# A change to a kernel

A Trainium2 kernel in Tile. Each change is traced through the code before it is run; then its result is given, and at the end why.

## The inputs

From the reference program:

~~~python
D_MODEL = 2048
BATCH = 1
SEQ = 512
DEPTH = 1
N_META = 16
BLOCK = 128
N_PAD = BLOCK - N_META
WINDOW = 128
ATT_HEADS = 16
ATT_KV_HEADS = 4
ATT_GROUP = ATT_HEADS // ATT_KV_HEADS
ATT_HEAD_DIM = D_MODEL // 32
ATT_WIDTH = ATT_HEADS * ATT_HEAD_DIM
ATT_KV_WIDTH = ATT_KV_HEADS * ATT_HEAD_DIM
ML_HEADS = 4
ML_V_DIM = D_MODEL // 8
ML_QK_DIM = ML_V_DIM // 2
ML_WIDTH = ML_HEADS * ML_V_DIM
ML_QK_WIDTH = ML_HEADS * ML_QK_DIM
CONV_WIDTH = 4
GATE_SOFTCAP = 15.0
IN_SIZES = (ATT_WIDTH, ATT_KV_WIDTH, ATT_KV_WIDTH,
            ML_QK_WIDTH, ML_QK_WIDTH, ML_WIDTH,
            ML_WIDTH, ML_HEADS, ML_HEADS)
IN_COLS = sum(IN_SIZES)
MIX_WIDTH = ATT_WIDTH + ML_WIDTH
D_FF = 4 * D_MODEL
N_BUCKETS = 32
MAX_DISTANCE = 128
EPS = 1e-6
NEG = -1e30
kernel_name = "hymba_swa_sink_mlstm_sqrelu"
_drawn_inputs = setup_inputs
def setup_inputs(seed: int = 0) -> dict:
    key = jax.random.key(seed)
    ks = jax.random.split(key, 16)
    f32 = jnp.float32
    nrm = lambda k, shape, s: jax.random.normal(k, shape, f32) * s
    return {
        "x": nrm(ks[0], (BATCH, SEQ, D_MODEL), 1.0),
        "meta_tokens": nrm(ks[1], (N_META, D_MODEL), 1.0),
        "w_in": nrm(ks[2], (DEPTH, D_MODEL, IN_COLS), D_MODEL ** -0.5),
        "conv_w": nrm(ks[3], (DEPTH, CONV_WIDTH, 2 * ML_QK_WIDTH), CONV_WIDTH ** -0.5),
        "conv_b": nrm(ks[4], (DEPTH, 2 * ML_QK_WIDTH), 0.01),
        "b_igate": nrm(ks[5], (DEPTH, ML_HEADS), 0.1),
        "b_fgate": jnp.linspace(3.0, 6.0, ML_HEADS, dtype=f32)[None] + nrm(ks[6], (DEPTH, ML_HEADS), 0.1),
        "attn_sinks": nrm(ks[7], (DEPTH, ATT_HEADS), 0.5),
        "rel_bias": nrm(ks[8], (N_BUCKETS, ATT_HEADS), 0.5),
        "mh_norm": 1.0 + nrm(ks[9], (DEPTH, ML_WIDTH), 0.02),
        "w_out": nrm(ks[10], (DEPTH, MIX_WIDTH, D_MODEL), MIX_WIDTH ** -0.5),
        "norm_mix": 1.0 + nrm(ks[11], (DEPTH, D_MODEL), 0.02),
        "norm_mlp": 1.0 + nrm(ks[12], (DEPTH, D_MODEL), 0.02),
        "w_up": nrm(ks[13], (DEPTH, D_MODEL, D_FF), D_MODEL ** -0.5),
        "w_down": nrm(ks[14], (DEPTH, D_FF, D_MODEL), D_FF ** -0.5),
        "norm_final": 1.0 + nrm(ks[15], (D_MODEL,), 0.02),
    }
def setup_inputs(seed=0):
    import zlib
    import numpy as np
    out = dict(_drawn_inputs(seed))
    spreads = {}
    factors = {'conv_b': 64.0,
     'b_igate': 25.133,
     'attn_sinks': 185.72,
     'mh_norm': 64.652,
     'norm_mix': 4.198,
     'norm_mlp': 10.885,
     'norm_final': 20.753}
    for name, (base, spread) in spreads.items():
        noise = np.random.default_rng([zlib.crc32(name.encode()), seed]).standard_normal(out[name].shape)
        drawn = base * np.exp(spread * noise) if base else spread * noise
        out[name] = __import__('jax').numpy.asarray(drawn.astype(out[name].dtype))
    for name, factor in factors.items():
        out[name] = (out[name] * factor).astype(out[name].dtype)
    return out
~~~

## The kernel

This version passes the check below. Parts that the changes do not touch are left out, as marked.

~~~python
import math
from contextlib import ExitStack
import numpy as np
import concourse.bass as bass
import concourse.tile as tile
from concourse import mybir
from concourse._compat import with_exitstack
F32 = mybir.dt.float32
F32R = mybir.dt.float32r
AF = mybir.ActivationFunctionType
ALU = mybir.AluOpType
PSUM = bass.MemoryType.PSUM
DRAM = bass.MemoryType.DRAM
P = 128
D = 2048
KT = D // P
SEQ = 512
NB = SEQ // P
META = 16
TOK = META + SEQ
HALF = TOK // 2
HEADS = 16
KV = 4
GRP = 4
HD = 64
MH = 4
MV = 256
FF = 8192
NBUCKET = 32
MAXDIST = 128
EPS = 1e-6
NEG = -1e30
NA0 = 4
WARM = 5
QB = 2
NQ = FF // P // 2
HTOK = SEQ // 2
NS_ = 3
MAN = {mybir.EngineType.PE}
ORDER = (0, 1, 3, 4, 6, 5, 2)
VL = 384
VM = 144
Q0, K0, V0, MQ0, MK0, MV0, MO0, G0 = 0, 1024, 1280, 1536, 2048, 2560, 3584, 4608
C_GMIX, C_GMLP, C_MH, C_CW, C_CB, C_SINK, C_GB, C_II = 0, 16, 32, 40, 72, 80, 96, 104
C_ID, C_TRI, C_MASK, C_ONE = 112, 240, 368, 496
C_N = 624
def q_columns():
    cols = []
    for ct in range(8):
        p, g = divmod(ct, GRP)
        for half in range(2):
            h = (2 * p + half) * GRP + g
            cols += list(range(h * HD, (h + 1) * HD))
    return np.array(cols)
def distance_onehot():
    exact = NBUCKET // 2
# ... lines 57 to 70 left out
def hybrid_layer(ctx, tc, io, out):
    nc = tc.nc
    pe, act, dve, pool, sync = nc.tensor, nc.scalar, nc.vector, nc.gpsimd, nc.sync
    cpool = ctx.enter_context(tc.tile_pool(name="cpool", bufs=1))
    wpool = ctx.enter_context(tc.tile_pool(name="wpool", bufs=3))
    xpool = ctx.enter_context(tc.tile_pool(name="xpool", bufs=1))
    gps = ctx.enter_context(tc.tile_pool(name="gps", bufs=4, space=PSUM))
    aps = ctx.enter_context(tc.tile_pool(name="aps", bufs=4, space=PSUM))
    dpool = ctx.enter_context(tc.tile_pool(name="dpool", bufs=1, space=DRAM))
    def bank(shape=(P, 512)):
        return gps.tile(list(shape), F32, tag="g", name="g")
    def abank(shape=(P, 512)):
        return aps.tile(list(shape), F32, tag="a", name="a")
    def xslot(i, shape):
        return xpool.tile(list(shape), F32R, tag=f"s{i}", name=f"s{i}")
    cst = cpool.tile([P, C_N], F32, name="cst")
# ... lines 87 to 94 left out
    mhalf = cpool.tile([P, 8], F32, name="mhalf")
    pool.memset(mhalf[:], -0.5)
    def split(dst_hi, dst_lo, src):
        act.copy(dst_hi, src)
        dve.tensor_tensor(out=dst_lo, in0=src, in1=dst_hi.bitcast(F32), op=ALU.subtract)
    def raw_tile():
        return wpool.tile([P, 2048], F32, tag="raw", name="raw", bufs=2)
    def hi_lo():
        hi = wpool.tile([P, 1024], F32R, tag="whi", name="whi")
        lo = wpool.tile([P, 1024], F32R, tag="wlo", name="wlo")
        return hi, lo
    def units(src):
        raw = raw_tile()
        sync.dma_start(out=raw[:], in_=src)
        for u in range(2):
            hi, lo = hi_lo()
            split(hi[:], lo[:], raw[:, u * 1024 : (u + 1) * 1024])
            yield hi, lo
    def rsqrt_mean(ssq, n, name, width, eps=None):
        v = cpool.tile([P, width], F32, name=name)
        if eps is None:
            pool.tensor_scalar(out=v[:], in0=ssq, scalar1=1.0 / n, scalar2=EPS, op0=ALU.mult, op1=ALU.add)
        else:
            pool.tensor_scalar(out=v[:], in0=ssq, scalar1=1.0 / n, scalar2=None, op0=ALU.mult)
            pool.tensor_tensor(out=v[:], in0=v[:], in1=eps, op=ALU.add)
        pool.tensor_tensor(out=v[:], in0=v[:], in1=mhalf[:, :width], op=ALU.pow)
        return v
    b1 = ExitStack()
    bpool = b1.enter_context(tc.tile_pool(name="bpool", bufs=1))
    qa = [bpool.tile([P, GRP, SEQ], F32, name=f"qa{p}") for p in range(2)]
    mq = bpool.tile([P, MH, SEQ], F32, name="mq")
    mk = bpool.tile([P, MH, TOK], F32, name="mk")
    rbc = bpool.tile([P, TOK], F32, name="rbc")
    xh, xl = [None] * KT, [None] * KT
    wtile = iter(range(64))
    def gemm_wide(bank=bank):
        ps = [bank((P, HALF)) for _ in range(2)]
        for u, (hi, lo) in enumerate(units(io["w1"][next(wtile)])):
# ... lines 133 to 142 left out
    def gemm_real():
        ps = bank()
        for u, (hi, lo) in enumerate(units(io["w1"][next(wtile)])):
            for j in range(8):
                kt = 8 * u + j
                wh, wl = hi[:, j * P : (j + 1) * P], lo[:, j * P : (j + 1) * P]
                xhr, xlr = xh[kt][:, META:], xl[kt][:, META:]
                pe.matmul(ps[:], wh, xhr, start=kt == 0, stop=False)
                pe.matmul(ps[:], wh, xlr, start=False, stop=False)
                pe.matmul(ps[:], wl, xhr, start=False, stop=kt == KT - 1)
        return ps
    groups = [(0, 1), (1, 1)] + [(k, 2) for k in range(2, KT, 2)]
    with tc.tile_pool(name="a0", bufs=1) as a0:
        ps0 = [bank() for _ in range(NA0)]
        warm = a0.tile([P, 256], F32, name="warm", tag="dg")
        dve.memset(warm[:], 0.0)
        act.copy(mhalf[:, :1], mhalf[:, 1:2])
        for _ in range(WARM):
            pe.matmul(ps0[0][:, :256], warm[:, :P], warm[:], start=True, stop=True)
        ssq = cpool.tile([P, NB + 1], F32, name="ssq")
        pool.memset(ssq[:], 1.0)
        def square_sums(b):
            n = P if b < NB else META
            xt = a0.tile([P, D], F32, name="xtok", bufs=2)
            sync.dma_start(out=xt[:n], in_=io["x"][b * P : (b + 1) * P] if b < NB else io["meta"])
            act.activation(xt[:n], xt[:n], AF.Square, accum_out=ssq[:n, b : b + 1])
        for k0, kn in groups:
            xr = a0.tile([P, kn, TOK], F32, name=f"xr{k0}")
# ... lines 171 to 201 left out
        dg = a0.tile([P, NB + 1, P], F32, name="dg", tag="dg")
# ... lines 203 to 211 left out
        rb = a0.tile([P, HEADS], F32, name="rb")
# ... lines 213 to 215 left out
        oh = a0.tile([P, VL + VM], F32, name="oh")
        sync.dma_start(out=oh[:], in_=io["oh"])
        vec = a0.tile([HEADS, VL + VM], F32, name="vec")
# ... lines 219 to 222 left out
        vdram = dpool.tile([HEADS, VL + VM], F32, name="vdram")
        sync.dma_start(out=vdram[:], in_=vec[:])
    def evac_q(ps, ct):
        p, g = divmod(ct, GRP)
        dve.scalar_tensor_tensor(
            out=qa[p][:, g], in0=ps[:], scalar=HD**-0.5, in1=rbc[:, META:], op0=ALU.mult, op1=ALU.mult
        )
    for ct in range(NA0):
        evac_q(ps0[ct], ct)
    def scale_rows(dst, ps):
        for s in range(2):
            sl = slice(s * HALF, (s + 1) * HALF)
            dve.tensor_tensor(out=dst[:, sl], in0=ps[s][:], in1=rbc[:, sl], op=ALU.mult)
    attn = ExitStack()
    apool = attn.enter_context(tc.tile_pool(name="apool", bufs=1, reuse_waits="tile"))
    vtok = apool.tile([P, NB, KV * HD], F32, name="vtok")
    vm = apool.tile([P, GRP, P], F32, name="vm")
    kz = {}
    def k_tile(p, ps):
        ks = apool.tile([P, TOK], F32, name="ks", tag="kv_t", bufs=1)
        scale_rows(ks, ps)
        for half in range(2):
            own, other = slice(half * HD, half * HD + HD), slice((1 - half) * HD, (1 - half) * HD + HD)
            zh, zl = (apool.tile([P, 832], F32R, name=f"kz{half}{i}") for i in range(2))
# ... lines 247 to 257 left out
    def v_tile(p):
        ps = gemm_wide()
        vs = apool.tile([P, TOK], F32, name="vs", tag="kv_t", bufs=1)
        vx = apool.tile([P, GRP, P], F32, name="vx", tag="pt", bufs=4)
# ... lines 262 to 276 left out
    def load_bias(p):
        b0 = apool.tile([P, 2 * GRP, 144], F32, name="b0")
        bb = apool.tile([P, 2 * GRP, 272], F32, name="bb")
        h0 = 2 * p * GRP
        W = VL + VM
        base = vdram[:]
        def win(off, pstep, n):
            return bass.AP(
                tensor=base.tensor, offset=base.offset + h0 * W + off,
                ap=[[pstep, P], [W, 2 * GRP], [1, n]],
            )
# ... lines 288 to 292 left out
    def attend(p, n):
# ... lines 294 to 297 left out
        pm = apool.tile([P, 2, GRP, META], F32, name="pm")
        m0 = 0 if n == 0 else 2 * P
        for half in range(2):
            kv = 2 * p + half
            pr = apool.tile([P, GRP, width], F32, name="pr", tag="pr", bufs=2)
            st = apool.tile([P, 5, GRP], F32, name="st", tag="st", bufs=4)
            mx, mn, es, den, rec = (st[:, i] for i in range(5))
            own, other = slice(half * HD, half * HD + HD), slice((1 - half) * HD, (1 - half) * HD + HD)
            qs = apool.tile([P, GRP, P], F32R, name="qs", tag="qs", bufs=QB)
# ... lines 307 to 339 left out
        for half in range(2):
# ... lines 341 to 343 left out
            own_t = apool.tile([P, GRP, P], F32, name="pt", tag="pt", bufs=4)
# ... lines 345 to 347 left out
            else:
                prev_t = apool.tile([P, GRP, P], F32, name="pt", tag="pt", bufs=4)
# ... lines 350 to 353 left out
                pts.append((own_t, prev_t))
        def keys(i, first, last):
            for half in range(2):
                c = (2 * p + half) * HD
                pe.matmul(
                    o[half * HD : half * HD + HD], vtok[:, n - i, c : c + HD],
                    pts[half][i][:].rearrange("p a b -> p (a b)"), start=first, stop=last,
                )
        def meta_keys(last):
            t = abank((P, P))
            pe.transpose(t[:], pm[:].rearrange("p a b c -> p (a b c)"), ident)
            pt = apool.tile([P, P], F32, name="pt", tag="pt", bufs=4)
            act.copy(pt[:], t[:])
            for g in range(GRP):
                pe.matmul(
                    o[:, g * P : (g + 1) * P], vm[:, g], pt[:], start=False, stop=last and g == GRP - 1
                )
# ... lines 371 to 375 left out
    def conv_tile(c):
        ps = gemm_wide()
        r = bpool.tile([P, TOK + 3], F32, name="cr", tag="cr", bufs=2)
        y = bpool.tile([P, TOK], F32, name="cy", tag="cy", bufs=1)
# ... lines 380 to 401 left out
    NS = NB + 1
    gt = {}
    def gate_tile():
        gr = bpool.tile([P, KT * 8], F32, name="gr")
        gw = bpool.tile([P, KT, 16], F32R, name="gw")
# ... lines 407 to 410 left out
        ps = [bank((P, HALF)) for _ in range(2)]
# ... lines 412 to 418 left out
        g16 = bpool.tile([16, TOK], F32, name="g16", tag="cy", bufs=1)
# ... lines 420 to 427 left out
        G = bpool.tile([P, NS, 8], F32, name="G")
# ... lines 429 to 436 left out
        def small(name):
            return bpool.tile([P, NS, MH], F32, name=name)
        li, lf, t1, t2, z, z2, acc = (small(f"gt{i}") for i in range(7))
# ... lines 440 to 463 left out
        b_, cb, wc, eb = (bpool.tile([P, NS * MH], F32, name=n) for n in ("gb_", "gcb", "gwc", "geb"))
# ... lines 465 to 471 left out
    def open_mlstm(mpool):
        ml["pool"] = mpool
        ml["v"] = mpool.tile([P, NB, MH, MV + 1], F32, name="mv1")
        ml["vm"] = mpool.tile([META, MH, MV + 1], F32, name="mvm")
        ml["C"] = mpool.tile([P, MH, MV + 1], F32, name="C")
        dve.memset(ml["v"][:, :, :, MV:], 1.0)
        dve.memset(ml["vm"][:, :, MV:], 1.0)
    def mv_tile(c):
        h, half = divmod(c, 2)
        ps = gemm_wide()
        vs = ml["pool"].tile([P, TOK], F32, name="mvs", bufs=1)
        scale_rows(vs, ps)
        t = abank((P, NB, P))
        for b in range(NB):
            pe.transpose(t[:, b], vs[:, META + b * P : META + (b + 1) * P], ident)
        act.copy(ml["v"][:, :, h, half * P : (half + 1) * P], t[:])
        t = abank((META, P))
        pe.transpose(t[:], vs[:, :META], ident)
        act.copy(ml["vm"][:, h, half * P : (half + 1) * P], t[:])
    def state_update(s):
# ... lines 492 to 496 left out
        kw = ml["pool"].tile([P, MH, P], F32, name="kw", bufs=1)
        v = ml["vm"] if s == 0 else ml["v"][:, s - 1]
        C = ml["C"]
# ... lines 500 to 512 left out
    def mlstm_block(n):
# ... lines 514 to 517 left out
        db = mp.tile([P, MH, P], F32, name="db", bufs=1)
# ... lines 519 to 525 left out
        e = mp.tile([P, MH, P], F32, name="e", bufs=1)
        qs = mp.tile([P, MH, P], F32, name="qs", bufs=1)
# ... lines 528 to 539 left out
        num = mp.tile([P, MH, MV + 1], F32, name="num", bufs=1)
        st = mp.tile([P, 3, MH], F32, name="mst", bufs=2)
        junk = mp.tile([P, MV], F32, name="mjunk", bufs=1)
# ... lines 543 to 574 left out
    def hm_raw(c):
        h, half = divmod(c, 2)
        return mk[:, h, META:] if half else mq[:, h]
    def mo_evac(c, ps):
        g = ml["pool"].tile([P, SEQ], F32, name=f"mo{c}")
        dve.tensor_tensor(out=g[:], in0=ps[:], in1=rbc[:, META:], op=ALU.mult)
        act.activation(g[:], g[:], AF.Sigmoid)
        return g
# ... lines 583 to 599 left out
    open_mlstm(mls.enter_context(tc.tile_pool(name="mpool", bufs=1, reuse_waits="tile")))
# ... lines 601 to 609 left out
    for kt in range(KT):
        ah[kt], al[kt] = xslot(2 * kt, (P, SEQ)), xslot(2 * kt + 1, (P, SEQ))
        if kt < 8:
            src = qa[kt // GRP][:, kt % GRP]
        else:
            c = kt - 8
            src = gates[c][:]
            dve.scalar_tensor_tensor(
                out=src, in0=hm_raw(c), scalar=mhn[:, c : c + 1], in1=src, op0=ALU.mult, op1=ALU.mult
            )
        split(ah[kt][:], al[kt][:], src)
    mls.close()
    b1.close()
    NJ = 4
    KQ = KT // 2
    hd = [[dpool.tile([P, 512], F32, name=f"hd{j}_{b}") for b in range(NB)] for j in range(NJ)]
    fdram = [dpool.tile([P, 4 * HTOK], F32, name=f"fd{i}") for i in range(NQ)]
    ssh = cpool.tile([P, NB, NJ], F32, name="ssh")
    def square_sum(junk, b, j, src):
        act.activation(junk, src, AF.Square, accum_out=ssh[:, b, j : j + 1])
    def tok_gemm(ps, stat, hi, lo, kts, first, last):
        for j, kt in enumerate(kts):
            wh, wl = hi[:, j * 512 : (j + 1) * 512], lo[:, j * 512 : (j + 1) * 512]
            for b in range(NB):
                a, c = stat(kt, b)
                pe.matmul(ps[b][:], a, wh, start=kt == first, stop=False)
                pe.matmul(ps[b][:], a, wl, start=False, stop=False)
                pe.matmul(ps[b][:], c, wh, start=False, stop=kt == last)
    def mix_stat(kt, b):
        t = slice(b * P, (b + 1) * P)
        return ah[kt][:, t], al[kt][:, t]
    b2s = ExitStack()
    b2 = b2s.enter_context(tc.tile_pool(name="b2", bufs=1, reuse_waits="tile"))
    yh, yl = {}, {}
    for p in ORDER:
        for j in range(2):
            yh[p, j] = b2.tile([P, 2, HTOK], F32R, name=f"yh{p}_{j}")
            yl[p, j] = b2.tile([P, 2, HTOK], F32R, name=f"yl{p}_{j}")
    def sum_tile():
        return b2.tile([P, 1024], F32, name="s", tag="s", bufs=NS_)
    def operand(src):
        w = hi_lo()
        split(w[0][:], w[1][:], src)
        return w
    def w_sum(dst, in0, in1, op):
        dve.tensor_tensor(out=dst[:], in0=in0, in1=in1, op=op)
    def up_quad(quad):
        raws = []
        for i in range(2):
            if quad % 2:
                raw = b2b.tile([P, 2048], F32, name=f"raw{i}")
            else:
                raw = raw_tile()
            sync.dma_start(out=raw[:], in_=io["w3"][quad, i])
            raws.append(raw)
        x11, x12 = raws[0][:, :1024], raws[0][:, 1024:]
        x22, x21 = raws[1][:, :1024], raws[1][:, 1024:]
        s1, s2, s3, s4 = (sum_tile() for _ in range(4))
        nb = abank if quad % 2 else bank
        pa, pb, pc = (nb((P, 2, HTOK)) for _ in range(3))
        pd = nb((P, HTOK))
        def product(p, w, out, q0=0, q1=KQ):
            for q in range(q0, q1):
                wh, wl = (t[:, q * P : (q + 1) * P] for t in w)
                ah_, al_ = yh[p, q // 2][:, q % 2], yl[p, q // 2][:, q % 2]
                pe.matmul(out, wh, ah_, start=q == 0, stop=False)
                pe.matmul(out, wh, al_, start=False, stop=False)
                pe.matmul(out, wl, ah_, start=False, stop=q == KQ - 1)
        pp2, pp6 = pa[:, 1], pd[:]
        if quad == 0:
            pp2, pp6 = pp6, pp2
            w_sum(s1, x21, x22, ALU.add)
            w_sum(s2, s1[:], x11, ALU.subtract)
            w_sum(s4, x12, s2[:], ALU.subtract)
            early = [(p, operand(src), o) for p, src, o in ((0, x11, pa[:, 0]), (1, x12, pp2), (2, s4[:], pc[:, 1]))]
            yield
            product(*early[0], 0, 2)
            yield
            for (p, w, o), q0 in zip(early, (2, 0, 0)):
                product(p, w, o, q0, KQ - 2)
            yield
            for p, w, o in early:
                product(p, w, o, KQ - 2, KQ)
            product(4, operand(s1[:]), pb[:, 1])
            product(3, operand(x22), pc[:, 0])
            w_sum(s3, x11, x21, ALU.subtract)
            product(6, operand(s3[:]), pb[:, 0])
            product(5, operand(s2[:]), pp6)
        else:
            product(0, operand(x11), pa[:, 0])
            product(1, operand(x12), pp2)
            product(3, operand(x22), pc[:, 0])
            w_sum(s1, x21, x22, ALU.add)
            w_sum(s2, s1[:], x11, ALU.subtract)
            product(4, operand(s1[:]), pb[:, 1])
            w_sum(s3, x11, x21, ALU.subtract)
            product(6, operand(s3[:]), pb[:, 0])
            w_sum(s4, x12, s2[:], ALU.subtract)
            product(5, operand(s2[:]), pp6)
            product(2, operand(s4[:]), pc[:, 1])
        d = b2b.tile([P, 4, HTOK], F32, name="d", bufs=2)
        sb = b2b.tile([P, HTOK], F32, name="sb")
        u2 = b2b.tile([P, 1, HTOK], F32, name="u2")
        u = b2b.tile([P, 2, HTOK], F32, name="u")
        act.copy(sb[:], pa[:, 0])
        dve.tensor_tensor(out=d[:, 0], in0=sb[:], in1=pp2, op=ALU.add)
        dve.tensor_tensor(out=u2[:, 0], in0=sb[:], in1=pp6, op=ALU.add)
        dve.tensor_tensor(out=u[:], in0=u2[:].to_broadcast([P, 2, HTOK]), in1=pb[:], op=ALU.add)
        dve.tensor_tensor(out=d[:, 3], in0=u[:, 0], in1=pb[:, 1], op=ALU.add)
        dve.tensor_tensor(out=d[:, 1:3], in0=u[:], in1=pc[:], op=ALU.add)
        flat = d[:].rearrange("p a b -> p (a b)")
        if quad < NQ - 1:
            act.activation(d[:], d[:], AF.Relu)
            act.activation(d[:], d[:], AF.Square)
            act.dma_start(out=fdram[quad][:], in_=flat)
        else:
            dve.scalar_tensor_tensor(out=d[:], in0=d[:], scalar=0.0, in1=d[:], op0=ALU.max, op1=ALU.mult)
            pool.dma_start(out=fdram[quad][:], in_=flat)
    first_quad = up_quad(0)
    with tc.tile_pool(name="b2a", bufs=1, reuse_waits="tile") as b2a:
        for j in range(NJ):
            cols = slice(j * 512, (j + 1) * 512)
            ps = [bank() for _ in range(NB)]
            hs = []
            for r in range(4):
                for u, (hi, lo) in enumerate(units(io["w2"][j, r])):
                    k0 = 4 * r + 2 * u
                    tok_gemm(ps, mix_stat, hi, lo, (k0, k0 + 1), 0, KT - 1)
                hs.append(b2a.tile([P, 512], F32, name=f"hs{r}", bufs=2))
                sync.dma_start(out=hs[r][:], in_=io["x"][r * P : (r + 1) * P, cols])
                if j > 0:
                    pool.tensor_scalar(
                        out=hs[r][:], in0=hs[r][:], scalar1=sc[:, r : r + 1], scalar2=1.0, op0=ALU.mult, op1=ALU.mult
                    )
            y = b2a.tile([P, 4, SEQ], F32, name="y")
            if j == 0:
# ... lines 746 to 753 left out
                epss = cpool.tile([P, NB], F32, name="epss")
# ... lines 755 to 765 left out
            def transposes(i, bs):
                for b in bs:
                    pe.transpose(ts[i][:, b], hs[b][:, i * P : (i + 1) * P], ident)
# ... lines 769 to 790 left out
            t1, t2, t4 = (b2a.tile([P, 2, HTOK], F32, name=f"t{i}")[:] for i in range(3))
# ... lines 792 to 804 left out
    ss2 = cpool.tile([P, NB], F32, name="ss2")
    dve.tensor_reduce(out=ss2[:], in_=ssh[:], op=ALU.add, axis=mybir.AxisListType.X)
    rstd2 = rsqrt_mean(ss2[:], D, "rstd2", NB, epss[:])
    r2 = cpool.tile([P, NB], F32, name="r2")
    pool.tensor_tensor(out=r2[:], in0=rstd2[:], in1=rstd2[:], op=ALU.mult)
    pool.tensor_tensor(out=r2[:], in0=r2[:], in1=sc[:], op=ALU.mult)
    with tc.tile_pool(name="b2b", bufs=1, reuse_waits="tile") as b2b:
        for _ in first_quad:
            pass
        for quad in range(1, NQ):
            for _ in up_quad(quad):
                pass
    b2s.close()
    NC = 8
    FK = FF // P // NC
    FQ = FK // 2
    PLAIN = (0, 1, 7, 3)
    SUMS = (2, 4, 5, 6)
    b3f = ctx.enter_context(tc.tile_pool(name="b3f", bufs=1, reuse_waits="tile"))
    b3r = ctx.enter_context(tc.tile_pool(name="b3r", bufs=1, reuse_waits="tile"))
    b3 = ctx.enter_context(tc.tile_pool(name="b3", bufs=1, reuse_waits="tile"))
    banks = iter(range(1 << 20))
    unit = {}
    xplain, xsums = (14, 15, 0, 1, 2, 3, 4, 5), range(6, 14)
    def gbank(shape=(P, 512)):
        return (bank, abank)[next(banks) // 4 % 2](shape)
    def f_unit(c, pair, f, src):
        shape = (P, 2, HTOK)
        i = 4 * pair + (PLAIN if f in PLAIN else SUMS).index(f)
        if f in PLAIN and c % 2:
            hi, lo = (b3r.tile(list(shape), F32R, name=f"r{i}_{n}") for n in range(2))
        else:
            slot = (xplain if f in PLAIN else xsums)[i]
            hi, lo = (xslot(2 * slot + n, shape) for n in range(2))
        unit[c, pair, f] = hi, lo
        split(hi[:], lo[:], src)
    frs = {}
    def f_load(c, pair):
        if c == pair == 0:
            fr = raw_tile()[:].rearrange("p (u a b) -> p u a b", u=2, a=4)
        else:
            fr = b3f.tile([P, 2, 4, HTOK], F32, name="fr", bufs=2)[:]
        frs[c, pair] = fr
        for u in range(2):
            (sync if c or pair == 0 else pool).dma_start(
                out=fr[:, u].rearrange("p a b -> p (a b)"), in_=fdram[c * FQ + 2 * pair + u][:]
            )
    def f_plain(c, pair):
        for f, i in zip(PLAIN, range(4)):
            f_unit(c, pair, f, frs[c, pair][:, :, i])
    def f_sums(c, pair):
        a11, a12, a21, a22 = (frs[c, pair][:, :, i] for i in range(4))
        s1, s2 = (b3.tile([P, 2, HTOK], F32, name=f"fs{i}")[:] for i in range(2))
        dve.tensor_tensor(out=s1, in0=a21, in1=a22, op=ALU.add)
        dve.tensor_tensor(out=s2, in0=s1, in1=a11, op=ALU.subtract)
        dve.tensor_tensor(out=a12, in0=a12, in1=s2, op=ALU.subtract)
        dve.tensor_tensor(out=a21, in0=a11, in1=a21, op=ALU.subtract)
        for f, src in ((2, a12), (4, s1), (5, s2), (6, a21)):
            f_unit(c, pair, f, src)
    raws_ = iter(range(1, 1 << 20))
    def raw3(src):
        raw = raw_tile() if next(raws_) % 3 < 2 else b3f.tile([P, 2048], F32, name="raw3")
        sync.dma_start(out=raw[:], in_=src)
        return raw
    def add_block(c, j, d):
        for b in range(NB):
            act.activation(d[:, b], d[:, b], AF.Copy, scale=r2[:, b : b + 1])
            pool.dma_start(out=hd[j][b][:], in_=d[:, b], accum_op=ALU.add)
    def f_stat(c, kt, b):
        t = slice(b % 2 * P, b % 2 * P + P)
        q = kt // 2
        hi, lo = unit[c, q // 2, ((0, 1), (7, 3))[b // 2][kt % 2]]
        return hi[:, q % 2, t], lo[:, q % 2, t]
    def down_classic(c, j, done):
        def stat(kt, b):
            return f_stat(c, kt, b)
        ps = [gbank() for _ in range(NB)]
        for r in range(2):
            raw = raw3(io["w4c"][c, j - 2, r])
            for u in range(2):
                hi, lo = operand(raw[:, u * 1024 : (u + 1) * 1024])
                k0 = 4 * r + 2 * u
                tok_gemm(ps, stat, hi, lo, (k0, k0 + 1), 0, FK - 1)
        done(c, j, ps)
    def classic_done(c, j, ps):
        d = b3.tile([P, NB, 512], F32, name="d", bufs=2)
        for b in range(NB):
            act.activation(d[:, b], ps[b][:], AF.Copy, scale=r2[:, b : b + 1])
            pool.dma_start(out=hd[j][b][:], in_=d[:, b], accum_op=ALU.add)
    def down_seven(c, j, done):
        raws = [raw3(io["w4w"][c, j, i]) for i in range(2)]
        y11, y21 = raws[0][:, :1024], raws[0][:, 1024:]
        y22, y12 = raws[1][:, :1024], raws[1][:, 1024:]
        t1, t2, t3, t4 = (b3.tile([P, 1024], F32, name="s", tag="s", bufs=NS_) for _ in range(4))
        ps = {}
        def product(p, w):
            ps[p] = gbank((P, 2, HTOK))
            wh, wl = w
            for t in range(2):
                for q in range(FQ):
                    hi, lo = unit[c, q // 2, p]
                    cols = slice(q * HTOK, (q + 1) * HTOK)
                    a, a2 = (x[:, q % 2, t * P : (t + 1) * P] for x in (hi, lo))
                    pe.matmul(ps[p][:, t], a, wh[:, cols], start=q == 0, stop=False)
                    pe.matmul(ps[p][:, t], a, wl[:, cols], start=False, stop=False)
                    pe.matmul(ps[p][:, t], a2, wh[:, cols], start=False, stop=q == FQ - 1)
        product(0, operand(y11))
        product(1, operand(y21))
        product(2, operand(y22))
        w_sum(t1, y12, y11, ALU.subtract)
        w_sum(t2, y22, t1[:], ALU.subtract)
        product(4, operand(t1[:]))
        w_sum(t3, y22, y12, ALU.subtract)
        product(5, operand(t2[:]))
        w_sum(t4, y21, t2[:], ALU.subtract)
        product(6, operand(t3[:]))
        product(3, operand(t4[:]))
        d = b3.tile([P, NB, 512], F32, name="d", bufs=2)
        sb = b3.tile([P, 2, HTOK], F32, name="sb")
        u0, u1 = (b3.tile([P, 2, HTOK], F32, name=f"u{i}") for i in range(2))
        act.copy(sb[:], ps[0][:])
        def c_out(row, col):
            return d[:, 2 * row : 2 * row + 2, col * HTOK : (col + 1) * HTOK]
        dve.tensor_tensor(out=c_out(0, 0), in0=sb[:], in1=ps[1][:], op=ALU.add)
        dve.tensor_tensor(out=u1[:], in0=sb[:], in1=ps[5][:], op=ALU.add)
        dve.tensor_tensor(out=u0[:], in0=u1[:], in1=ps[6][:], op=ALU.add)
        dve.tensor_tensor(out=u1[:], in0=u1[:], in1=ps[4][:], op=ALU.add)
        dve.tensor_tensor(out=c_out(0, 1), in0=u1[:], in1=ps[2][:], op=ALU.add)
        dve.tensor_tensor(out=c_out(1, 1), in0=u0[:], in1=ps[4][:], op=ALU.add)
        dve.tensor_tensor(out=c_out(1, 0), in0=u0[:], in1=ps[3][:], op=ALU.add)
        done(c, j, d)
    def prepare(c, part):
        for pair in range(2):
            if part == f_plain:
                f_load(c, pair)
            part(c, pair)
    prepare(0, f_plain)
    for c in range(NC - 1):
        if c == 0:
            down_classic(c, 3, classic_done)
            prepare(c, f_sums)
        down_seven(c, 0, add_block)
        down_seven(c, 1, add_block)
        prepare(c + 1, f_plain)
        if c == 0:
            down_classic(c, 2, classic_done)
        else:
            down_seven(c, 2, add_block)
            down_classic(c, 3, classic_done)
        prepare(c + 1, f_sums)
    c = NC - 1
    h1 = [[None] * NJ for _ in range(NB)]
    nf = b3f.tile([P, 2, 4, HTOK], F32, name="fr", bufs=2)[:].rearrange("p a b c -> p (a b c)")
    junk = b3.tile([P, 512], F32, name="junk")
    sync.dma_start(out=nf, in_=io["nf"])
    def load_h1(j):
        for b in range(NB):
            slot = xplain[2 * b + j // 2]
            h1[b][j] = xpool.tile([P, 512], F32, tag=f"s{2 * slot + j % 2}", name=f"h{b}_{j}")
            sync.dma_start(out=h1[b][j][:], in_=hd[j][b][:])
    def add_mlp(src, b, j):
        h = h1[b][j][:]
        dve.scalar_tensor_tensor(out=h, in0=src, scalar=r2[:, b : b + 1], in1=h, op0=ALU.mult, op1=ALU.add)
        square_sum(junk[:], b, j, h)
    def last_done(c, j, blk):
        load_h1(j)
        for b in range(NB):
            add_mlp(blk[b][:] if j == 2 else blk[:, b], b, j)
            dve.tensor_tensor(out=h1[b][j][:], in0=h1[b][j][:], in1=nf[:, j * 512 : (j + 1) * 512], op=ALU.mult)
    down_seven(c, 0, last_done)
    down_seven(c, 1, last_done)
    down_classic(c, 2, last_done)
    load_h1(3)
    wh, wl = [], []
    for r in range(2):
        raw = raw3(io["w4c"][c, 1, r])
        for j in range(4):
            kt = 4 * r + j
            wh.append(xslot(2 * xsums[kt], (P, 512)))
            wl.append(xslot(2 * xsums[kt] + 1, (P, 512)))
            split(wh[kt][:], wl[kt][:], raw[:, j * 512 : (j + 1) * 512])
    for b in range(NB):
        ps = gbank()
        tok = slice(b * P, (b + 1) * P)
        for kt in range(FK):
            a, a2 = f_stat(c, kt, b)
            pe.matmul(ps[:], a, wh[kt][:], start=kt == 0, stop=False)
            pe.matmul(ps[:], a, wl[kt][:], start=False, stop=False)
            pe.matmul(ps[:], a2, wh[kt][:], start=False, stop=kt == FK - 1)
        add_mlp(ps[:], b, 3)
        s1 = b3.tile([P, 1], F32, name=f"s1_{b}")
        dve.tensor_reduce(out=s1[:], in_=ssh[:, b], op=ALU.add, axis=mybir.AxisListType.X)
# ... lines 997 to 1009 left out
def layouts(inputs):
# ... lines 1011 to 1015 left out
    cols = q_columns()
    def kslab(w):
        return w.reshape(KT, P, -1).transpose(1, 0, 2)
# ... lines 1019 to 1024 left out
    tiles += [w_in[:, MO0 + i * P : MO0 + (i + 1) * P] for i in range(8)]
    w1 = np.stack([kslab(t).reshape(P, 2048) for t in tiles])
    wg = kslab(w_in[:, G0 : G0 + 8]).reshape(P, KT * 8)
    w_out = a["w_out"][0]
    w_out = np.concatenate([w_out[cols], w_out[1024:]], axis=0)
    w2 = w_out.reshape(4, 4, P, 4, 512).transpose(3, 0, 2, 1, 4).reshape(4, 4, P, 2048)
    w3 = a["w_up"][0].reshape(4, 2, 2, P, NQ, 2, P)
    w3 = [[w3[:, kh, :, :, :, i].transpose(3, 2, 0, 1, 4).reshape(NQ, P, 1024) for kh in range(2)] for i in range(2)]
    w3 = np.stack(
        [np.concatenate([w3[0][0], w3[0][1]], axis=2), np.concatenate([w3[1][1], w3[1][0]], axis=2)], axis=1
    )
    w4 = a["w_down"][0].reshape(8, 2, 4, P, 4, 512).transpose(0, 4, 1, 3, 2, 5).reshape(8, 4, 2, P, 2048)
    w4c = w4[:, 2:]
    w4q = a["w_down"][0].reshape(8, 4, 2, P, 4, 2, 256)[:, :, :, :, :3]
    w4q = w4q.transpose(0, 4, 2, 5, 3, 1, 6).reshape(8, 3, 2, 2, P, 1024)
    w4w = np.stack(
        [np.concatenate([w4q[:, :, 0, 0], w4q[:, :, 1, 0]], axis=3), np.concatenate([w4q[:, :, 1, 1], w4q[:, :, 0, 1]], axis=3)],
        axis=2,
    )
    cst = np.zeros((P, C_N), f32)
    s = np.arange(P)
    cst[:, C_ID : C_ID + P] = np.eye(P, dtype=f32)
    causal = s[:, None] <= s[None, :]
    cst[:, C_TRI : C_TRI + P] = causal
    cst[:, C_MASK : C_MASK + P] = np.where(causal, f32(0.0), f32(NEG))
    cst[:, C_ONE : C_ONE + P] = 1.0
    cst[:16, C_II : C_II + 8] = np.concatenate([np.eye(8, dtype=f32)] * 2)
    cst[:, C_GMIX : C_GMIX + KT] = a["norm_mix"][0].reshape(KT, P).T
    cst[:, C_GMLP : C_GMLP + KT] = a["norm_mlp"][0].reshape(KT, P).T
    cst[:, C_MH : C_MH + 8] = a["mh_norm"][0].reshape(8, P).T
    cst[:, C_CW : C_CW + 32] = a["conv_w"][0].reshape(4, 8, P).transpose(2, 1, 0).reshape(P, 32)
    cst[:, C_CB : C_CB + 8] = a["conv_b"][0].reshape(8, P).T
    cst[:, C_SINK : C_SINK + HEADS] = a["attn_sinks"][0][None]
    cst[:, C_GB : C_GB + 4] = a["b_igate"][0][None]
    cst[:, C_GB + 4 : C_GB + 8] = a["b_fgate"][0][None]
    nf = np.broadcast_to(a["norm_final"][None], (P, D))
# ... lines 1061 to 1065 left out
def kernel(**inputs):
# ... lines 1067 to 1069 left out
    arrays, io = {}, {}
    for name, v in layouts(inputs).items():
        arrays[f"in_{name}_dram"] = v
        io[name] = nc.dram_tensor(
            f"in_{name}_dram", v.shape, mybir.dt.from_np(v.dtype), kind="ExternalInput"
        ).ap()
    out = nc.dram_tensor("out_0_dram", (SEQ, D), F32, kind="ExternalOutput").ap()
# ... lines 1077 to 1081 left out
~~~

## The check

Each version is built for the chip and then run in the instruction-level simulator with its race detector on. The run must end, and the outputs must be finite and agree with the reference within bounds. A version can fail by a data race, a semaphore race, a deadlock, NaN or inf, wrong values, a read of memory that it has not written, or a refusal by the build. The simulator fills memory that was never written with NaN and refuses most reads of bytes that still belong to an earlier tile. Tile gives a tile its slot at its first write; tiles of one tag take their slots in the order in which the code first writes them, while other ready work may be reordered; a deadlock over slots is found when the kernel is built.

## Change 1, to the kernel above

~~~diff
--- before.py
+++ after.py
@@ -37,7 +37,7 @@
 HTOK = SEQ // 2
 NS_ = 3
 MAN = {mybir.EngineType.PE}
-ORDER = (0, 1, 3, 4, 6, 5, 2)
+ORDER = (0, 1, 5, 4, 6, 2, 3)
 VL = 384
 VM = 144
 Q0, K0, V0, MQ0, MK0, MV0, MO0, G0 = 0, 1024, 1280, 1536, 2048, 2560, 3584, 4608
@@ -623,7 +623,8 @@
     NJ = 4
     KQ = KT // 2
     hd = [[dpool.tile([P, 512], F32, name=f"hd{j}_{b}") for b in range(NB)] for j in range(NJ)]
-    fdram = [dpool.tile([P, 4 * HTOK], F32, name=f"fd{i}") for i in range(NQ)]
+    NC = 8
+    fdram = [[dpool.tile([P, 4, 2, HTOK], F32, name=f"fd{i}_{n}") for n in range(2)] for i in range(NQ // 2)]
     ssh = cpool.tile([P, NB, NJ], F32, name="ssh")
     def square_sum(junk, b, j, src):
         act.activation(junk, src, AF.Square, accum_out=ssh[:, b, j : j + 1])
@@ -666,18 +667,17 @@
         x22, x21 = raws[1][:, :1024], raws[1][:, 1024:]
         s1, s2, s3, s4 = (sum_tile() for _ in range(4))
         nb = abank if quad % 2 else bank
-        pa, pb, pc = (nb((P, 2, HTOK)) for _ in range(3))
-        pd = nb((P, HTOK))
-        def product(p, w, out, q0=0, q1=KQ):
+        def product(p, w, out, q0=0, q1=KQ, start=True):
             for q in range(q0, q1):
                 wh, wl = (t[:, q * P : (q + 1) * P] for t in w)
                 ah_, al_ = yh[p, q // 2][:, q % 2], yl[p, q // 2][:, q % 2]
-                pe.matmul(out, wh, ah_, start=q == 0, stop=False)
-                pe.matmul(out, wh, al_, start=False, stop=False)
-                pe.matmul(out, wl, ah_, start=False, stop=q == KQ - 1)
-        pp2, pp6 = pa[:, 1], pd[:]
+                pe.matmul(out, wh, ah_, start=start and q == 0, stop=False, skip_group_check=True)
+                pe.matmul(out, wh, al_, start=False, stop=False, skip_group_check=True)
+                pe.matmul(out, wl, ah_, start=False, stop=q == KQ - 1, skip_group_check=True)
         if quad == 0:
-            pp2, pp6 = pp6, pp2
+            pa, pb, pc = (nb((P, 2, HTOK)) for _ in range(3))
+            pd = nb((P, HTOK))
+            pp2, pp6 = pd[:], pa[:, 1]
             w_sum(s1, x21, x22, ALU.add)
             w_sum(s2, s1[:], x11, ALU.subtract)
             w_sum(s4, x12, s2[:], ALU.subtract)
@@ -695,36 +695,49 @@
             w_sum(s3, x11, x21, ALU.subtract)
             product(6, operand(s3[:]), pb[:, 0])
             product(5, operand(s2[:]), pp6)
+            d = b2b.tile([P, 4, HTOK], F32, name="d", bufs=2)
+            v = b2b.tile([P, 4, HTOK], F32, name="fs")
+            sb, u2, u = v[:, 2], v[:, 3], v[:, :2]
+            act.copy(sb, pa[:, 0])
+            dve.tensor_tensor(out=d[:, 0], in0=sb, in1=pp2, op=ALU.add)
+            dve.tensor_tensor(out=u2, in0=sb, in1=pp6, op=ALU.add)
+            dve.tensor_tensor(out=u, in0=v[:, 3:].to_broadcast([P, 2, HTOK]), in1=pb[:], op=ALU.add)
+            dve.tensor_tensor(out=d[:, 3], in0=u[:, 0], in1=pb[:, 1], op=ALU.add)
+            dve.tensor_tensor(out=d[:, 1:3], in0=u, in1=pc[:], op=ALU.add)
+            act.activation(d[:], d[:], AF.Relu)
         else:
-            product(0, operand(x11), pa[:, 0])
-            product(1, operand(x12), pp2)
-            product(3, operand(x22), pc[:, 0])
+            X, B = nb((P, HTOK)), nb((P, 2, HTOK))
+            W, Q = B[:, 0], B[:, 1]
+            d = b2b.tile([P, 4, HTOK], F32, name="d", bufs=2)
+            product(0, operand(x11), X[:])
+            act.copy(d[:, 0], X[:])
             w_sum(s1, x21, x22, ALU.add)
             w_sum(s2, s1[:], x11, ALU.subtract)
-            product(4, operand(s1[:]), pb[:, 1])
+            product(1, operand(x12), W)
+            product(5, operand(s2[:]), X[:], start=False)
+            dve.tensor_tensor(out=d[:, 0], in0=d[:, 0], in1=W, op=ALU.add)
+            act.copy(d[:, 2], X[:])
+            product(4, operand(s1[:]), Q)
             w_sum(s3, x11, x21, ALU.subtract)
-            product(6, operand(s3[:]), pb[:, 0])
+            act.copy(d[:, 1], Q)
+            product(6, operand(s3[:]), X[:], start=False)
             w_sum(s4, x12, s2[:], ALU.subtract)
-            product(5, operand(s2[:]), pp6)
-            product(2, operand(s4[:]), pc[:, 1])
-        d = b2b.tile([P, 4, HTOK], F32, name="d", bufs=2)
-        sb = b2b.tile([P, HTOK], F32, name="sb")
-        u2 = b2b.tile([P, 1, HTOK], F32, name="u2")
-        u = b2b.tile([P, 2, HTOK], F32, name="u")
-        act.copy(sb[:], pa[:, 0])
-        dve.tensor_tensor(out=d[:, 0], in0=sb[:], in1=pp2, op=ALU.add)
-        dve.tensor_tensor(out=u2[:, 0], in0=sb[:], in1=pp6, op=ALU.add)
-        dve.tensor_tensor(out=u[:], in0=u2[:].to_broadcast([P, 2, HTOK]), in1=pb[:], op=ALU.add)
-        dve.tensor_tensor(out=d[:, 3], in0=u[:, 0], in1=pb[:, 1], op=ALU.add)
-        dve.tensor_tensor(out=d[:, 1:3], in0=u[:], in1=pc[:], op=ALU.add)
-        flat = d[:].rearrange("p a b -> p (a b)")
-        if quad < NQ - 1:
-            act.activation(d[:], d[:], AF.Relu)
-            act.activation(d[:], d[:], AF.Square)
-            act.dma_start(out=fdram[quad][:], in_=flat)
-        else:
-            dve.scalar_tensor_tensor(out=d[:], in0=d[:], scalar=0.0, in1=d[:], op0=ALU.max, op1=ALU.mult)
-            pool.dma_start(out=fdram[quad][:], in_=flat)
+            act.copy(d[:, 3], X[:])
+            product(2, operand(s4[:]), Q, start=False)
+            dve.tensor_tensor(out=d[:, 3], in0=d[:, 3], in1=d[:, 1], op=ALU.add)
+            act.activation(d[:, 0], d[:, 0], AF.Relu)
+            product(3, operand(x22), X[:], start=False)
+            dve.tensor_tensor(out=d[:, 2], in0=d[:, 2], in1=Q, op=ALU.add)
+            act.activation(d[:, 2:4], d[:, 2:4], AF.Relu)
+            act.activation(d[:, 1], X[:], AF.Relu)
+        act.activation(d[:], d[:], AF.Square)
+        fs = b2b.tile([P, 4, HTOK], F32, name="fs")
+        dve.tensor_tensor(out=fs[:, 0], in0=d[:, 2], in1=d[:, 3], op=ALU.add)
+        dve.tensor_tensor(out=fs[:, 1], in0=fs[:, 0], in1=d[:, 0], op=ALU.subtract)
+        dve.tensor_tensor(out=fs[:, 2], in0=d[:, 2], in1=d[:, 0], op=ALU.subtract)
+        dve.tensor_tensor(out=fs[:, 3], in0=d[:, 1], in1=fs[:, 1], op=ALU.subtract)
+        act.dma_start(out=fdram[quad // 2][0][:, :, quad % 2], in_=d[:])
+        act.dma_start(out=fdram[quad // 2][1][:, :, quad % 2], in_=fs[:])
     first_quad = up_quad(0)
     with tc.tile_pool(name="b2a", bufs=1, reuse_waits="tile") as b2a:
         for j in range(NJ):
@@ -815,9 +828,9 @@
             for _ in up_quad(quad):
                 pass
     b2s.close()
-    NC = 8
     FK = FF // P // NC
     FQ = FK // 2
+    FPOS = (0, 1, 7, 3, 4, 5, 6, 2)
     PLAIN = (0, 1, 7, 3)
     SUMS = (2, 4, 5, 6)
     b3f = ctx.enter_context(tc.tile_pool(name="b3f", bufs=1, reuse_waits="tile"))
@@ -828,7 +841,7 @@
     xplain, xsums = (14, 15, 0, 1, 2, 3, 4, 5), range(6, 14)
     def gbank(shape=(P, 512)):
         return (bank, abank)[next(banks) // 4 % 2](shape)
-    def f_unit(c, pair, f, src):
+    def f_unit(c, pair, f):
         shape = (P, 2, HTOK)
         i = 4 * pair + (PLAIN if f in PLAIN else SUMS).index(f)
         if f in PLAIN and c % 2:
@@ -837,33 +850,17 @@
             slot = (xplain if f in PLAIN else xsums)[i]
             hi, lo = (xslot(2 * slot + n, shape) for n in range(2))
         unit[c, pair, f] = hi, lo
-        split(hi[:], lo[:], src)
-    frs = {}
-    def f_load(c, pair):
-        if c == pair == 0:
-            fr = raw_tile()[:].rearrange("p (u a b) -> p u a b", u=2, a=4)
-        else:
-            fr = b3f.tile([P, 2, 4, HTOK], F32, name="fr", bufs=2)[:]
-        frs[c, pair] = fr
-        for u in range(2):
-            (sync if c or pair == 0 else pool).dma_start(
-                out=fr[:, u].rearrange("p a b -> p (a b)"), in_=fdram[c * FQ + 2 * pair + u][:]
-            )
-    def f_plain(c, pair):
-        for f, i in zip(PLAIN, range(4)):
-            f_unit(c, pair, f, frs[c, pair][:, :, i])
-    def f_sums(c, pair):
-        a11, a12, a21, a22 = (frs[c, pair][:, :, i] for i in range(4))
-        s1, s2 = (b3.tile([P, 2, HTOK], F32, name=f"fs{i}")[:] for i in range(2))
-        dve.tensor_tensor(out=s1, in0=a21, in1=a22, op=ALU.add)
-        dve.tensor_tensor(out=s2, in0=s1, in1=a11, op=ALU.subtract)
-        dve.tensor_tensor(out=a12, in0=a12, in1=s2, op=ALU.subtract)
-        dve.tensor_tensor(out=a21, in0=a11, in1=a21, op=ALU.subtract)
-        for f, src in ((2, a12), (4, s1), (5, s2), (6, a21)):
-            f_unit(c, pair, f, src)
+        pos = FPOS.index(f)
+        fu = b3f.tile([P, 2, HTOK], F32, name="fu", bufs=5)
+        sync.dma_start(out=fu[:], in_=fdram[2 * c + pair][pos // 4][:, pos % 4])
+        split(hi[:], lo[:], fu[:])
+    def prepare(c, fs):
+        for f in fs:
+            for pair in range(2):
+                f_unit(c, pair, f)
     raws_ = iter(range(1, 1 << 20))
     def raw3(src):
-        raw = raw_tile() if next(raws_) % 3 < 2 else b3f.tile([P, 2048], F32, name="raw3")
+        raw = raw_tile() if next(raws_) % 4 < 2 else b3f.tile([P, 2048], F32, name="raw3", bufs=2)
         sync.dma_start(out=raw[:], in_=src)
         return raw
     def add_block(c, j, d):
@@ -880,7 +877,7 @@
             return f_stat(c, kt, b)
         ps = [gbank() for _ in range(NB)]
         for r in range(2):
-            raw = raw3(io["w4c"][c, j - 2, r])
+            raw = raw3(io["w4c"][0, r])
             for u in range(2):
                 hi, lo = operand(raw[:, u * 1024 : (u + 1) * 1024])
                 k0 = 4 * r + 2 * u
@@ -893,68 +890,58 @@
             pool.dma_start(out=hd[j][b][:], in_=d[:, b], accum_op=ALU.add)
     def down_seven(c, j, done):
         raws = [raw3(io["w4w"][c, j, i]) for i in range(2)]
-        y11, y21 = raws[0][:, :1024], raws[0][:, 1024:]
-        y22, y12 = raws[1][:, :1024], raws[1][:, 1024:]
+        y11, y12 = raws[0][:, :1024], raws[0][:, 1024:]
+        y21, y22 = raws[1][:, :1024], raws[1][:, 1024:]
         t1, t2, t3, t4 = (b3.tile([P, 1024], F32, name="s", tag="s", bufs=NS_) for _ in range(4))
-        ps = {}
-        def product(p, w):
-            ps[p] = gbank((P, 2, HTOK))
+        X, W, Q = bank((P, 2, HTOK)), abank((P, 2, HTOK)), abank((P, 2, HTOK))
+        d = b3.tile([P, NB, 512], F32, name="d", bufs=2)
+        def product(p, w, out, start=True):
             wh, wl = w
             for t in range(2):
                 for q in range(FQ):
                     hi, lo = unit[c, q // 2, p]
                     cols = slice(q * HTOK, (q + 1) * HTOK)
                     a, a2 = (x[:, q % 2, t * P : (t + 1) * P] for x in (hi, lo))
-                    pe.matmul(ps[p][:, t], a, wh[:, cols], start=q == 0, stop=False)
-                    pe.matmul(ps[p][:, t], a, wl[:, cols], start=False, stop=False)
-                    pe.matmul(ps[p][:, t], a2, wh[:, cols], start=False, stop=q == FQ - 1)
-        product(0, operand(y11))
-        product(1, operand(y21))
-        product(2, operand(y22))
+                    last = t == 1 and q == FQ - 1
+                    pe.matmul(out[:, t], a, wh[:, cols], start=start and t == q == 0, stop=False, skip_group_check=True)
+                    pe.matmul(out[:, t], a, wl[:, cols], start=False, stop=False, skip_group_check=True)
+                    pe.matmul(out[:, t], a2, wh[:, cols], start=False, stop=last, skip_group_check=True)
+        def c_out(row, col):
+            return d[:, 2 * row : 2 * row + 2, col * HTOK : (col + 1) * HTOK]
+        product(0, operand(y11), X)
+        act.copy(c_out(0, 0), X[:])
         w_sum(t1, y12, y11, ALU.subtract)
         w_sum(t2, y22, t1[:], ALU.subtract)
-        product(4, operand(t1[:]))
-        w_sum(t3, y22, y12, ALU.subtract)
-        product(5, operand(t2[:]))
+        product(1, operand(y21), W)
+        product(5, operand(t2[:]), X, start=False)
+        dve.tensor_tensor(out=c_out(0, 0), in0=c_out(0, 0), in1=W[:], op=ALU.add)
+        act.copy(c_out(0, 1), X[:])
+        w_sum(t3, y12, y22, ALU.subtract)
+        product(4, operand(t1[:]), Q)
+        act.copy(c_out(1, 0), Q[:])
         w_sum(t4, y21, t2[:], ALU.subtract)
-        product(6, operand(t3[:]))
-        product(3, operand(t4[:]))
-        d = b3.tile([P, NB, 512], F32, name="d", bufs=2)
-        sb = b3.tile([P, 2, HTOK], F32, name="sb")
-        u0, u1 = (b3.tile([P, 2, HTOK], F32, name=f"u{i}") for i in range(2))
-        act.copy(sb[:], ps[0][:])
-        def c_out(row, col):
-            return d[:, 2 * row : 2 * row + 2, col * HTOK : (col + 1) * HTOK]
-        dve.tensor_tensor(out=c_out(0, 0), in0=sb[:], in1=ps[1][:], op=ALU.add)
-        dve.tensor_tensor(out=u1[:], in0=sb[:], in1=ps[5][:], op=ALU.add)
-        dve.tensor_tensor(out=u0[:], in0=u1[:], in1=ps[6][:], op=ALU.add)
-        dve.tensor_tensor(out=u1[:], in0=u1[:], in1=ps[4][:], op=ALU.add)
-        dve.tensor_tensor(out=c_out(0, 1), in0=u1[:], in1=ps[2][:], op=ALU.add)
-        dve.tensor_tensor(out=c_out(1, 1), in0=u0[:], in1=ps[4][:], op=ALU.add)
-        dve.tensor_tensor(out=c_out(1, 0), in0=u0[:], in1=ps[3][:], op=ALU.add)
+        product(6, operand(t3[:]), X, start=False)
+        act.copy(c_out(1, 1), X[:])
+        product(2, operand(y22), Q, start=False)
+        dve.tensor_tensor(out=c_out(1, 1), in0=c_out(1, 1), in1=c_out(1, 0), op=ALU.add)
+        product(3, operand(t4[:]), X, start=False)
+        dve.tensor_tensor(out=c_out(0, 1), in0=c_out(0, 1), in1=Q[:], op=ALU.add)
+        act.copy(c_out(1, 0), X[:])
         done(c, j, d)
-    def prepare(c, part):
-        for pair in range(2):
-            if part == f_plain:
-                f_load(c, pair)
-            part(c, pair)
-    prepare(0, f_plain)
+    prepare(0, PLAIN)
+    down_classic(0, 3, classic_done)
+    prepare(0, (5, 4, 6, 2))
     for c in range(NC - 1):
-        if c == 0:
-            down_classic(c, 3, classic_done)
-            prepare(c, f_sums)
-        down_seven(c, 0, add_block)
-        down_seven(c, 1, add_block)
-        prepare(c + 1, f_plain)
-        if c == 0:
-            down_classic(c, 2, classic_done)
-        else:
-            down_seven(c, 2, add_block)
-            down_classic(c, 3, classic_done)
-        prepare(c + 1, f_sums)
+        for j in range(3 if c == 0 else 4):
+            down_seven(c, j, add_block)
+            if j == 1:
+                prepare(c + 1, (0, 1, 3))
+        prepare(c + 1, (5, 4, 6, 2))
+        if c == NC - 2:
+            prepare(c + 1, (7,))
     c = NC - 1
     h1 = [[None] * NJ for _ in range(NB)]
-    nf = b3f.tile([P, 2, 4, HTOK], F32, name="fr", bufs=2)[:].rearrange("p a b c -> p (a b c)")
+    nf = b3f.tile([P, D], F32, name="nf")[:]
     junk = b3.tile([P, 512], F32, name="junk")
     sync.dma_start(out=nf, in_=io["nf"])
     def load_h1(j):
@@ -969,15 +956,15 @@
     def last_done(c, j, blk):
         load_h1(j)
         for b in range(NB):
-            add_mlp(blk[b][:] if j == 2 else blk[:, b], b, j)
+            add_mlp(blk[:, b], b, j)
             dve.tensor_tensor(out=h1[b][j][:], in0=h1[b][j][:], in1=nf[:, j * 512 : (j + 1) * 512], op=ALU.mult)
     down_seven(c, 0, last_done)
     down_seven(c, 1, last_done)
-    down_classic(c, 2, last_done)
+    down_seven(c, 2, last_done)
     load_h1(3)
     wh, wl = [], []
     for r in range(2):
-        raw = raw3(io["w4c"][c, 1, r])
+        raw = raw3(io["w4c"][1, r])
         for j in range(4):
             kt = 4 * r + j
             wh.append(xslot(2 * xsums[kt], (P, 512)))
@@ -1034,12 +1021,11 @@
         [np.concatenate([w3[0][0], w3[0][1]], axis=2), np.concatenate([w3[1][1], w3[1][0]], axis=2)], axis=1
     )
     w4 = a["w_down"][0].reshape(8, 2, 4, P, 4, 512).transpose(0, 4, 1, 3, 2, 5).reshape(8, 4, 2, P, 2048)
-    w4c = w4[:, 2:]
-    w4q = a["w_down"][0].reshape(8, 4, 2, P, 4, 2, 256)[:, :, :, :, :3]
-    w4q = w4q.transpose(0, 4, 2, 5, 3, 1, 6).reshape(8, 3, 2, 2, P, 1024)
+    w4c = w4[[0, 7], 3]
+    w4q = a["w_down"][0].reshape(8, 4, 2, P, 4, 2, 256)
+    w4q = w4q.transpose(0, 4, 2, 5, 3, 1, 6).reshape(8, 4, 2, 2, P, 1024)
     w4w = np.stack(
-        [np.concatenate([w4q[:, :, 0, 0], w4q[:, :, 1, 0]], axis=3), np.concatenate([w4q[:, :, 1, 1], w4q[:, :, 0, 1]], axis=3)],
-        axis=2,
+        [np.concatenate([w4q[:, :, i, 0], w4q[:, :, i, 1]], axis=3) for i in range(2)], axis=2
     )
     cst = np.zeros((P, C_N), f32)
     s = np.arange(P)
~~~

### Trace

1. Hunks in order.
   - `ORDER` changes the order in which `yh`/`yl` are created.
   - `fdram` becomes 16 pairs of DRAM tiles `[P, 4, 2, HTOK]`, and `NC` moves up.
   - `up_quad` gets `start=` and `skip_group_check`. Quad 0 keeps four banks and puts `sb, u2, u` into one `fs` tile. The other quads use `X` and `B` (two banks). All quads write `d` and `fs` to DRAM.
   - `f_unit` loads one operand through `fu` (bufs=5). `f_load`, `f_plain` and `f_sums` go.
   - `raw3` uses modulo 4 and bufs=2.
   - `down_seven` uses `X` in tag g, and `W` and `Q` in tag a.
   - The chunk loop, `nf`, the last chunk and the weight layouts `w4c`, `w4w` change.

2. `ORDER`. The only printed use is the creation loop, which still creates all seven p, each with j 0 and 1, under the same names. Only placement moves. The lines that fill `yh`/`yl` are not printed, and no unseen use is assumed.

3. `up_quad`, algebra for quad ≥ 1. The old outputs, with p_i for the products, are d0 = p0+p1, d3 = p0+p5+p6+p4, d1 = p0+p5+p6+p3 and d2 = p0+p5+p4+p2. New sequence:
   - X = p0 is copied to d0, and W = p1 is added to it.
   - X = p0+p5 is copied to d2.
   - Q = p4 is copied to d1.
   - X = p0+p5+p6 is copied to d3, and `in1=d[:, 1]` adds p4.
   - Q = p4+p2 is added to d2.
   - X gains p3, and `act.activation(d[:, 1], X[:], AF.Relu)` writes d1.

   All four agree. The overwrite of d1 follows its read in d3 in program order, and Tile orders that write after the read.

4. Do the accumulations find their written-bits set? The Trainium skill on PSUM says a starting matmul clears the bits of the whole 2 KiB bank over its quadrants and leaves the data.
   - X is alone in its bank. Product 0 starts at q=0, and products 5, 6 and 3 pass `start=False`, so they add.
   - B holds W and Q. `product(4, operand(s1[:]), Q)` starts and clears W's bits as well. W gets no further matmul, and its data stays for the DVE add.
   - Product 4 sets Q's bits, so product 2 adds to them.

   No sum is lost.

5. Could PE write Q while DVE reads W in the same bank? W and Q belong to one tile `B`, and Tile serializes two engines on one bank within a tensor. X is copied by `act.copy(d[:, 0], X[:])` before product 5 in program order, and an overlap on the same tile is ordered. The suspicion closes.

6. Quad 0. Product 0 goes to `pa[:, 0]`, 1 to `pd`, 2 to `pc[:, 1]`. Products 4, 3, 6 and 5 then start in the other halves after the early ones have ended. A start in `pc[:, 0]` clears the bits of `pc[:, 1]`, whose product 2 had finished with `product(p, w, o, KQ - 2, KQ)`. Nothing adds there later.
   - `v` has 4 rows: u in 0–1, sb in 2, u2 in 3. `v[:, 3:]` is `[P, 1, HTOK]`, legal for the broadcast.
   - The later `fs` tile has the same tag with one slot. Its first write, `fs[:, 0]`, comes after the last read of `v` (the `d[:, 1:3]` add), so the slot frees with no cycle.

7. Slots in the up phase.
   - Tag s has 3 slots: s1, s2, s3, then s4 needs s1's slot. s1 is last read by `operand(s1[:])` of product 4, which precedes s4's `w_sum`. The next quad's s1 needs a free slot, such as s2's, last read by s4's sum.
   - The `whi`/`wlo` pairs advance in product order, each released by an earlier product.
   - `d` has 2 slots, released by the DMA two quads earlier.
   - b2b bytes apart from raws: old d 8192 + sb 1024 + u2 1024 + u 2048 = 12288. New d 8192 + fs 4096 = 12288, equal.

8. DRAM layout. Quad 0 writes `fdram[0][0][:, :, 0]`, quad 1 writes `[:, :, 1]`, quad 31 writes `fdram[15][..][:, :, 1]`. The source is `[P, 4, 256]` and the destination the same shape. The reader takes `fdram[2 * c + pair][pos // 4][:, pos % 4]` = `[P, 2, 256]`. The old quad index 4c+2·pair+u halves to 2c+pair. At c=7, pair=1 that is 15. Both u parts are written in the up loop before any load, and Tile orders the load after those DMAs.

9. Operand meaning. `FPOS` positions 0–3 are f 0, 1, 7, 3 = a11, a12, a21, a22, as `PLAIN` had them. Position 4 is f4 = a21+a22, and 5 is f5 = f4−a11. Position 6 is f6 = a21−a11, and 7 is f2 = a12−f5. f6 has changed sign. Is that wrong? `w_sum(t3, y12, y22, ALU.subtract)` also flips t3, so the product is unchanged.

10. `down_seven`, algebra. The old outputs are c00 = p0+p1, c01 = p0+p5+p4+p2, c11 = p0+p5+p6+p4 and c10 = p0+p5+p6+p3. New: c00 = X, then +W. c01 = X after p5, then +Q with p4+p2. c10 temporarily holds p4 and is added to c11 = X after p6. X gains p3 and is copied to c10. All agree, and every part of `d` is written before `done`.

11. Bits in `down_seven`. Each bank holds t=0 and t=1. With a start for each t, the second start would clear the first half's bits and product 5 would overwrite there. The code has `start=start and t == q == 0`. One start clears the bank, t=1 finds clear bits and overwrites, and both halves end with set bits. Products 5, 6, 3 on X and 2 on Q then add in both halves. Stop falls only at t=1. The Trainium skill says the last-matmul flag has no observable effect, and the calls pass `skip_group_check=True`. Each copy of X depends on all earlier matmuls to that tile.

12. Weights. `w4q` becomes (8,4,2,2,P,1024). Entry i of `w4w` is [i,0] beside [i,1], so raws[0] is y11|y12 and raws[1] is y21|y22, matching the new unpacking. `w4[[0, 7], 3]` has adjacent advanced indices and gives (2,2,P,2048). Index 0 serves `down_classic(0, 3)` and index 1 the final block with c=7, j=3. Coverage: c=0 has j 3 classic plus 0–2, c=1..6 have 0–3, c=7 has 0–2 plus the final block. Each (c, j) occurs once.

13. Unit lifetimes.
    - c=0: `prepare(0, PLAIN)` fills xplain. `prepare(1, (0, 1, 3))` goes to b3r between j=1 and j=2, so `down_seven(0, 2)` still has its units. The sums of c=1 replace xsums after j=2.
    - c=1: units of c=2 take xplain after `down_seven(0, 2)`, their last reader.
    - c=6: sums and `(7,)` of c=7 are prepared. f 7 is not read in c=1..6, since the seven products are 0,1,5,4,6,2,3. The final `f_stat` needs (7, pair, 7), and `if c == NC - 2` supplies it.
    - `load_h1` takes xplain slots after c=6 is over, while c=7's plain units are in b3r. `wh`/`wl` take xsums after `down_seven(c, 2)`.

14. Raws and banks. Counter 1 gives `raw_tile`, 2 b3f; then 3 b3f with 4 raw, and 5 raw with 6 b3f. Each pair takes one of each, so two slots per tag cannot block. `X` is one of four g slots, `W`, `Q` two of four a slots. The last `gbank` calls are counts 4–7, giving `abank`, free by then.

15. Space in b3f+b3. Old b3f is 16384+8192 = 24576. Old b3 is fs 4096, s 12288, d 16384, sb/u 6144, junk 2048 = 40960; together 65536. New b3f is fu 10240 + raw3 16384 + nf 8192 = 34816. New b3 is 12288+16384+2048 = 30720; together 65536. The totals are equal, with the small `s1_` tiles unchanged.

16. Operands. DVE adds take at most one PSUM input, and Pool never touches PSUM. The DMAs cast nothing, since `fu` and `fdram` are F32.

17. Weighing. No fault was found. The riskiest new access is the accumulation of product 5 into both halves of `X` in `down_seven`, closed by `start=start and t == q == 0`. The rest of the risk is in the unprinted fill of `yh`/`yl` and in the group check. The forecast is a pass.

Verdict before the run: it passes the check (chance of passing: 88 in 100).

### Result

The version passed the check. It also gave the right result on a Trainium2 chip.

## Why change 1 passed

A near version deadlocked:

~~~text
DeadlockException: Deadlock detected!
Tile h1_0_21028 (needed by I-21029, InstDMACopy from kernel.py::951) is waiting for a slot of tag 's0' of pool 'xpool' (bufs=1); all of that tag's slots are held by s0_20791.
Tile h1_1_21268 (needed by I-21269, InstDMACopy from kernel.py::951) is waiting for a slot of tag 's1' of pool 'xpool' (bufs=1); all of that tag's slots are held by s1_20792.
Tile h3_0_21032 (needed by I-21033, InstDMACopy from kernel.py::951) is waiting for a slot of tag 's8' of pool 'xpool' (bufs=1); all of that tag's slots are held by s8_20797.
[cut]
~~~

From that version to this one:

~~~diff
--- before.py
+++ after.py
@@ -845,5 +845,5 @@
         shape = (P, 2, HTOK)
         i = 4 * pair + (PLAIN if f in PLAIN else SUMS).index(f)
-        if f in PLAIN and f != 7 and c % 2:
+        if f in PLAIN and c % 2:
             hi, lo = (b3r.tile(list(shape), F32R, name=f"r{i}_{n}") for n in range(2))
         else:
~~~

The easiest place to break is the lifetime of unit 7 in the last chunk. `down_seven` never reads it, but the final `f_stat` does, for `b` 2 and 3. `prepare(c + 1, (7,))` therefore creates it, and it must live past every `load_h1`.

`load_h1` puts h tiles in `xplain` slots. For `j` = 0, `b` = 1 takes `xplain[2]` = 0, tag `s0`, and `b` = 3 takes `xplain[6]` = 4, tag `s8`. For `j` = 1 they take `s1` and `s9`. Unit 7 has `i` = 2 for pair 0 and 6 for pair 1, which are the same two slots.

The passing line `if f in PLAIN and c % 2:` sends chunk 7's unit 7 to `b3r`. The near line adds `f != 7` and sends it to `xslot`. The printed part of its message names `h1_0` on `s0`, `h1_1` on `s1` and `h3_0` on `s8`, each held by an earlier tile. Those holders are likely the unit-7 halves, freed only by the final matmuls. The h loads are written earlier than those matmuls.

Tags with `bufs=1` are filled in code order; that rule comes from the check's text, and the message shows its result. The accumulation risk in `down_seven` is closed by `start=start and t == q == 0` and the skill's bank-wide clear of written-bits.

The trace in hindsight. Step 13 decided it: "`load_h1` takes xplain slots after c=6 is over, while c=7's plain units are in b3r", with `(7,)` prepared for the final `f_stat`. Step 17 ranked the accumulation into `X` as riskier; the near run shows the slot choice also carries weight.
Step 6 is false in "then start in the other halves" for products 4 and 6: both go to `pb`, which no early product uses. Step 7's "s1, s2, s3, then s4" is false for quad 0. There s4 is written third, and s2's last read is `operand(s2[:])`, not s4's sum. Neither changes the outcome.
The result settles the doubts on `skip_group_check` and the left-out fill of `yh`/`yl`.

To carry over. When a change delays or moves the creation of an operand kept for a final phase, compute its slot tag and the tags of tiles allocated before its last read; with `bufs=1`, a shared tag there can deadlock the build.
